# A change to a kernel

A Trainium2 kernel in raw Bass. Each change is traced through the code before it is run; then its result is given, and at the end why.

## The inputs

From the reference program:

~~~python
D_MODEL = 1024
BATCH = 1
SEQ = 256
DEPTH = 2
ATTN_WIDTH = D_MODEL // 2
RNN_WIDTH = D_MODEL - ATTN_WIDTH
DIFF_HEAD_DIM = 64
N_DIFF_HEADS = ATTN_WIDTH // (2 * DIFF_HEAD_DIM)
V_HEAD_DIM = 2 * DIFF_HEAD_DIM
ROT_DIM = DIFF_HEAD_DIM // 4
ROPE_THETA = 500000.0
LRU_BLOCK = 64
N_LRU_BLOCKS = RNN_WIDTH // LRU_BLOCK
CONV_WIDTH = 4
LRU_C = 8.0
D_FF = 4 * D_MODEL
PLE_DIM = 256
Q_BLOCK = 128
EPS = 1e-6
IN_WIDTH = 3 * ATTN_WIDTH + 2 * RNN_WIDTH
DEPTH_2 = 4
N_MIXERS = 3
N_A = (DEPTH_2 + 2) // 3
N_B = (DEPTH_2 + 1) // 3
N_C = DEPTH_2 // 3
N_HEADS = 16
HEAD_DIM = D_MODEL // N_HEADS
D_FF_2 = ((8 * D_MODEL // 3 + 127) // 128) * 128
ROT_DIM_2 = HEAD_DIM // 4
NEG = -1e30
MOBA_BLOCK = 256
MOBA_TOPK = 3
MOBA_Q_CHUNK = 32
MLA_Q_RANK = 384
MLA_KV_RANK = 256
MLA_NOPE = 64
MLA_ROPE = 32
MLA_V = 64
MLA_IN = MLA_Q_RANK + MLA_KV_RANK + MLA_ROPE
_drawn_inputs = setup_inputs
def setup_inputs(seed=0):
    out = dict(first_inputs(seed))
    for name, value in second_inputs(seed + 1).items():
        if name != "x":
            out[name + "_2"] = value
    return out
def setup_inputs(seed=0):
    import zlib
    import numpy as np
    out = dict(_drawn_inputs(seed))
    spreads = {}
    factors = {'lam_q': 3.231,
     'b_gate_a': 8.0,
     'b_gate_x': 8.0,
     'g_ple': 6.744,
     'norm_ffn1_2': 4.065,
     'norm_ffn2_2': 4.866,
     'mla_q_norm_2': 8.0,
     'mla_kv_norm_2': 8.0,
     'final_norm_2': 2.783}
    for name, (base, spread) in spreads.items():
        noise = np.random.default_rng([zlib.crc32(name.encode()), seed]).standard_normal(out[name].shape)
        drawn = base * np.exp(spread * noise) if base else spread * noise
        out[name] = __import__('jax').numpy.asarray(drawn.astype(out[name].dtype))
    for name, factor in factors.items():
        out[name] = (out[name] * factor).astype(out[name].dtype)
    return out
~~~

## The kernel

This version passes the check below. Parts that the changes do not touch are left out, as marked.

~~~python
import math
from contextlib import ExitStack
import numpy as np
import concourse.bass as bass
from concourse import mybir
P = 128
SEQ, D = 256, 1024
TT = SEQ // P
KT = D // P
CH = 2048
RAW, SPLIT = 6, 3
HALF = CH // 2
# ... lines 13 to 17 left out
HEADS, HD = 16, 64
MLA_QR, MLA_KVR, MLA_ROPE = 384, 256, 32
MLA_HD = HD + MLA_ROPE
# ... lines 21 to 27 left out
CHUNKS_MIX_A, CHUNKS_PLE = 14, 5
# ... lines 29 to 34 left out
N_NORMS = 3 * DEPTH_A + 1 + 3 * DEPTH_B + 1
# ... lines 36 to 38 left out
L_CONV, L_CONVB, L_BA, L_BX, L_LAM, L_SUB, L_END = 0, 16, 20, 24, 28, 32, 33
class Signals:
    def __init__(self, known, take):
        self.known, self.take = known, take
        self.sems, self.count, self.marks = {}, {}, {}
    def sem(self, name):
        if name not in self.sems:
            self.sems[name] = self.take(name)
            self.count[name] = 0
        return self.sems[name]
    def sig(self, name, key, by=1):
        sem = self.sem(name)
        self.count[name] += by
        assert (name, key) not in self.marks, (name, key)
        self.marks[name, key] = self.count[name]
        return sem, by
    def when(self, name, key):
        return self.sem(name), 1 if self.known is None else self.known[name, key]
# ... lines 57 to 69 left out
def write(nc, known, stream, x, pT, positions, gains, gains_T, lam_qk, lru_cols, gates, consts, out):
# ... lines 71 to 74 left out
    with ctx:
        def sb(name, shape, dt=f32):
            return ctx.enter_context(nc.sbuf_tensor(name, shape, dt))
        S = Signals(known, lambda name: ctx.enter_context(nc.semaphore(name)))
        sig, when = S.sig, S.when
# ... lines 80 to 86 left out
        big = sb("big", [P, 10256])
# ... lines 88 to 92 left out
        ropeA = sb("ropeA", [P, 2, SEQ])
# ... lines 94 to 103 left out
        def cut(at, *shape):
            n = int(np.prod(shape))
            v = big[:, at:at + n]
            if len(shape) == 2:
                return v.rearrange("p (a b) -> p a b", a=shape[0])
            if len(shape) == 3:
                return v.rearrange("p (a b c) -> p a b c", a=shape[0], b=shape[1])
            return v
        f_act, f_hid, f_gate, f_up, f_bg, f_bu, f_sum = [cut(512 * i, 512) for i in range(7)]
# ... lines 113 to 115 left out
        a_q, a_k = cut(0, 4, SEQ), cut(1024, 4, SEQ)
        a_v = cut(2048, TT, 512)
        a_gr, a_xc, a_r, a_i, a_a, a_th = [cut(3072 + 1024 * i, 4, SEQ) for i in range(6)]
        a_x = cut(9216, 4, SEQ + 3)
        a_bd = xn[:, 0, :].rearrange("p (m f) -> p m f", m=8)
        a_o = cut(5120, TT, 512)
        a_dump = cut(7168, 8, P)
        rb_cos, rb_sin = a_x[:, 0, 3:3 + SEQ], diag
        b_q, b_k, b_v = cut(0, KT, SEQ), cut(2048, KT, SEQ), cut(4096, TT, D)
        s_l, s_w = [[cut(6144 + 1536 * i + 768 * j, 2, CAUSAL) for j in range(2)] for i in range(2)]
        m_q, m_k, m_v = cut(0, HEADS, SEQ), cut(4096, HEADS, SEQ), cut(8192, TT, D)
        p_in = cut(4096, 2, SEQ)
        partner = [gain[:, 512 * j:512 * j + 512] for j in range(2)]
        m_pT = [cut(6144 + 2 * CAUSAL * i, 2, CAUSAL) for i in range(2)]
# ... lines 130 to 154 left out
        def split_lo(dve, c, j=0, i=0):
            k = c + j
            if isinstance(i, int) and k + RAW * i >= N_CHUNKS:
                return
            dve.wait_ge(hi_done, k + 1 + RAW * i)
            dve.tensor_tensor(w_lo[:, k % SPLIT, :], raw[:, k % RAW, :], w_hi[:, k % SPLIT, :],
                              ALU.subtract).then_inc(lo_done, 1)
# ... lines 162 to 277 left out
        def x_high(act, n, b):
            act.wait_ge(*when("transposed", (n, b)))
            for kt in (2 * b, 2 * b + 1):
                last = act.activation(xT[:, kt, 0, :], tb[:, b, (kt % 2) * SEQ:(kt % 2 + 1) * SEQ], ACT.Copy,
                                      scale=gain_T[:, n, kt:kt + 1])
# ... lines 283 to 286 left out
        def factor_act(act, n, kind):
            for t in range(TT):
                h_ready(act, n, t, 0)
                h_ready(act, n, t, 1)
                to = xn[:, t, :] if n != BRIDGE + 1 else cut(4096 + D * t, D)
                act.activation(to, h[:, t, :], ACT.Square, accum_out=ss[:, t:t + 1]).then_inc(*sig("sumsq", (n, t)))
            if n == BRIDGE + 1:
                for t in range(TT):
                    act.wait_ge(*when("gained", t))
                    act.activation(cut(4096 + D * (2 + t), D), xn[:, t, :], ACT.Square,
# ... lines 297 to 308 left out
        def spread(pe, n, to=tb[:, 3, 0:SEQ]):
# ... lines 310 to 315 left out
            dve.tensor_tensor(b, a, a, ALU.mult).then_inc(*sig("own", (key, "sq")))
            dve.wait_ge(*when("own", (key, "sq")))
            dve.tensor_tensor(b, b, mean, ALU.mult).then_inc(*sig("own", (key, "xm")))
            dve.wait_ge(*when("own", (key, "xm")))
            dve.tensor_scalar(b, b, -0.5, 1.5, ALU.mult, ALU.add).then_inc(*sig("own", (key, "nt")))
            dve.wait_ge(*when("own", (key, "nt")))
            dve.tensor_tensor(out_, b, a, ALU.mult).then_inc(*sig("own", (key, "rstd")))
# ... lines 323 to 332 left out
        def factor_dve(dve, n, kind):
# ... lines 334 to 338 left out
                dve.tensor_tensor(r2, first_rstd, first_rstd, ALU.mult).then_inc(*sig("own", "bridge0"))
# ... lines 340 to 342 left out
                dve.tensor_tensor(ss2, ss2, r2, ALU.mult).then_inc(*sig("own", "bridge1"))
# ... lines 344 to 346 left out
                dve.tensor_tensor(rstd, rstd, first_rstd, ALU.mult).then_inc(*sig("own", "bridge2"))
# ... lines 348 to 353 left out
            if kind == "mlp":
                dve.tensor_tensor(row_scale, rstd, rstd, ALU.mult).then_inc(*sig("own", (n, "scale")))
                dve.wait_ge(*when("own", (n, "scale")))
            if kind == "ffn":
                dve.tensor_scalar(row_scale, rstd, 0.5, None, ALU.mult).then_inc(*sig("own", (n, "scale")))
                dve.wait_ge(*when("own", (n, "scale")))
# ... lines 360 to 389 left out
        def residual(dve, n, c_last, scale=None):
            for nn in range(2):
                for t in range(TT):
# ... lines 393 to 399 left out
                    dve.scalar_tensor_tensor(hv, acc[:, 2 * t + nn, :], 1.0 if scale is None else scale[:, t:t + 1], hv,
# ... lines 401 to 478 left out
        def mlp_dve(dve, l, c, n):
# ... lines 480 to 493 left out
            with dve.Fori(0, (PAIRS_A - 1) // 3) as i:
                for j in range(3):
                    split_lo(dve, c, 2 * j + SPLIT, i)
                    hidden(j + 1, 1 + 2 * j, i)
                    split_lo(dve, c, 1 + 2 * j + SPLIT, i)
# ... lines 499 to 558 left out
        def ffn_dve(dve, f, c, n):
# ... lines 560 to 584 left out
            split_lo(dve, c, SPLIT)
            up_sum(0, 1)
            gate(0)
            split_lo(dve, c, 1 + SPLIT)
# ... lines 589 to 593 left out
            def turn(i):
                for j in range(2):
                    gate_sum(j + 1, 2 + 3 * j, i)
                    gate(j + 1, i)
                    split_lo(dve, c, 2 + 3 * j + SPLIT, i)
                    up_sum(j + 1, 3 + 3 * j, i)
                    hidden(j + 1, i)
                    split_lo(dve, c, 3 + 3 * j + SPLIT, i)
                    hidden_lo(j + 1, i)
                    if j == 0 or not (isinstance(i, int) and i == LAST_TURN):
                        split_lo(dve, c, 4 + 3 * j + SPLIT, i)
# ... lines 605 to 643 left out
        def end_act(act):
            def square(t, nn):
                h_ready(act, END, t, nn)
                part = slice(nn * 512, (nn + 1) * 512)
                return act.activation(cut(D * t + 512 * nn, 512), h[:, t, part], ACT.Square,
# ... lines 649 to 652 left out
            act.preload_act_table_set("sqrt_and_others")
# ... lines 654 to 659 left out
            for t in range(TT):
# ... lines 661 to 663 left out
                act.activation(xn[:, t, part], xn[:, t, part], ACT.Copy, scale=e_rstd[:, t:t + 1])\
# ... lines 665 to 689 left out
        def ple_act(act, l, c, n):
# ... lines 691 to 694 left out
            act.preload_act_table_set("sigmoid_and_others")
            act.wait_ge(*when("rstd", n))
            for nn in range(2):
                for t in range(TT):
# ... lines 699 to 702 left out
                    act.activation(xn[:, t, nn * 512:(nn + 1) * 512], acc[:, 2 * t + nn, :], ACT.Sigmoid,
                                   scale=rstd[:, t:t + 1]).then_inc(*sig("gate", (l, t, nn)))
            split_hi(act, c, 3 + SPLIT)
        def ple_dve(dve, l, c, n):
            dve.wait_ge(*when("p_hi", l))
            dve.tensor_tensor(cat[:, 6:8, 1, :], p_in, cat[:, 6:8, 0, :], ALU.subtract).then_inc(*sig("p_lo", l))
            for j in range(3):
                split_lo(dve, c, j + SPLIT)
# ... lines 711 to 719 left out
                    dve.tensor_tensor(g, tb[:, 2 * nn + t, :], g, ALU.mult).then_inc(*sig("own", ("ple", l, t, nn)))
# ... lines 721 to 724 left out
        def heads_out(pe, i, m, v, w):
# ... lines 726 to 728 left out
            o = [acc[HD * u:HD * u + HD, head_bank(g), at:at + SEQ] for u in range(2)]
            for u in range(2):
                hd = 2 * m + u
                pe.matmul(o[u], v[:, 0, hd * HD:(hd + 1) * HD], w(u)[:, 0:SEQ], start=True, stop=True)
            for u in range(2):
                hd = 2 * m + u
                last = pe.matmul(o[u][:, P:SEQ], v[:, 1, hd * HD:(hd + 1) * HD], w(u)[:, SEQ:CAUSAL], start=False,
# ... lines 736 to 773 left out
        def out_dve(dve, n, c):
# ... lines 775 to 781 left out
            split_lo(dve, c, 1 + SPLIT)
# ... lines 783 to 787 left out
        UNITS = KT * 2
        FED = 12
        BLOCKS = [[], [], [], [], [], [], [0, 1, 2, 3], list(range(4, 10)), list(range(10, 18))]
        def plan(turned, per_step, ahead):
            seq = []
            for e in range(3, FED):
                for u in range(UNITS):
                    if turned and u == 4 and (e - 1) % 3 == 0:
                        seq.append(("turn", e - 1))
                    seq.append(("product", e, u))
            first, rest = seq[:ahead], seq[ahead:]
            steps = []
            for p in range(HEADS // 2 + 1):
                units = rest[per_step * p:per_step * (p + 1)] + [("block", k) for k in BLOCKS[p]]
                n = -(-len(units) // 3)
                steps.append([units[0:n], units[n:2 * n], units[2 * n:]])
            return first, steps
        PLAN = {"moba": plan(True, 24, 6), "stick": plan(False, 22, 6)}
# ... lines 806 to 815 left out
        class Feed:
            def __init__(self, pe, kind, i, c, c_out):
                self.pe, self.kind, self.i, self.c, self.c_out = pe, kind, i, c, c_out
                self.first, self.steps = PLAN[kind]
# ... lines 820 to 834 left out
            def product(self, e, u, after=None):
# ... lines 836 to 846 left out
                if u == UNITS - 1:
# ... lines 848 to 862 left out
            def run(self, units):
                for unit in units:
                    if unit[0] != "turn":
                        {"product": self.product, "block": self.block}[unit[0]](*unit[1:])
            def begin(self, n):
                for u in range(UNITS):
                    self.product(0, u, x_ready(self.pe, n))
                for u in range(UNITS):
                    if u == 11:
                        spread(self.pe, n)
                    self.product(1, u)
                self.pe.wait_ge(*when("rb", n))
                for u in range(UNITS):
                    self.product(2, u)
                self.run(self.first)
            def some(self, p, part):
                self.run(self.steps[p][part])
        def shift(act, dst, bank, done):
            for a in range(0, P, HD):
                for to, of in ((a, a + HD // 2), (a + HD // 2, a)):
                    last = act.activation(dst[to:to + HD // 2, :], bank[of:of + HD // 2, :], ACT.Copy)
            last.then_inc(*sig("shifted", done))
        def take_dve(dve, kind, i, c, n, e):
            used(dve, c + e)
            by_rb(dve, two(q_or_k(e)), two(fed_bank(e)), n, e == 0,
                  HD ** -0.5 if (kind, e % 3) == ("stick", 0) else None).then_inc(*sig("taken", (i, e)))
# ... lines 889 to 893 left out
        def turn_tables(dve, i, n):
            dve.wait_ge(*when("rb", n))
            dve.tensor_tensor(ropeA[:, 0, :], rb, cst[:, C_COSM:C_COSM + SEQ], ALU.mult)
            dve.tensor_tensor(ropeA[:, 1, :], rb, cst[:, C_SINM:C_SINM + SEQ], ALU.mult).then_inc(*sig("own", ("tables", "b", i)))
            dve.wait_ge(*when("own", ("tables", "b", i)))
        def turn_dve(dve, i, c, e):
            b, r = two(q_or_k(e)), two(partner[e % 3])
            cos, sin = [ropeA[:, j, :].unsqueeze(1).to_broadcast([P, 2, SEQ]) for j in range(2)]
            dve.wait_ge(*when("shifted", (i, e)))
            dve.tensor_tensor(b, two(fed_bank(e)), cos, ALU.mult).then_inc(*sig("bank_read", (i, e)))
            dve.tensor_tensor(r, r, sin, ALU.mult).then_inc(*sig("own", ("turn", i, e)))
            dve.wait_ge(*when("own", ("turn", i, e)))
            dve.tensor_tensor(b, b, r, ALU.add).then_inc(*sig("turned", (i, e)))
        def v_take(act, i, c, e):
            used(act, c + e)
            g = e // 3
            for t in range(TT):
                last = act.activation(b_v[:, t, g * SEQ:(g + 1) * SEQ], fed_bank(e)[:, t * SEQ:(t + 1) * SEQ], ACT.Copy,
                                      scale=rstd[:, t:t + 1])
            last.then_inc(*sig("v_out", (i, g)))
        def feed_act(act, kind, i, c, c_out, units):
            for unit in units:
                if unit[0] == "product" and unit[2] == UNITS - 1:
# ... lines 917 to 925 left out
        def feed_dve(dve, kind, i, c, c_out, n, units):
            for unit in units:
                if unit[0] == "product" and unit[2] == UNITS - 1:
# ... lines 929 to 932 left out
                    if not (kind == "moba" and unit[1] == FED - 1):
                        split_lo(dve, c, unit[1] + SPLIT)
                if unit[0] == "turn":
                    turn_dve(dve, i, c, unit[1])
                if unit == ("block", 7):
                    split_lo(dve, c_out, SPLIT)
# ... lines 939 to 947 left out
        def qkv_dve(dve, kind, i, c, n):
            if kind == "moba":
                turn_tables(dve, i, n)
                split_lo(dve, c, SPLIT)
                turn_dve(dve, i, c, 0)
                turn_dve(dve, i, c, 1)
            else:
                take_dve(dve, kind, i, c, n, 0)
                split_lo(dve, c, SPLIT)
                take_dve(dve, kind, i, c, n, 1)
            split_lo(dve, c, 1 + SPLIT)
            split_lo(dve, c, 2 + SPLIT)
            feed_dve(dve, kind, i, c, c + FED, n, PLAN[kind][0])
        def of_head(buf):
            return lambda hd: buf[HD * (hd % 2):HD * (hd % 2 + 1), hd // 2, :]
        N_PAIRS = HEADS // 2
        def softmax_pe(pe, i, c_out, n, q, k, v, p_T, feed, qk_ready, v_ready):
            for p in range(N_PAIRS + 1):
                if p < N_PAIRS:
# ... lines 967 to 989 left out
                feed.some(p, 0)
                feed.some(p, 1)
# ... lines 992 to 996 left out
                feed.some(p, 2)
            out_rest(pe, i, c_out, n)
        def softmax_act(act, i, scale, p_T, joined, behind, behind_cat=None):
            for p in range(N_PAIRS + 1):
# ... lines 1001 to 1011 left out
                if p < N_PAIRS:
                    act.wait_ge(*when("top", (i, p)))
                    for u in range(2):
                        hd, dst = 2 * p + u, probs[:, 2 * (p % 2) + u, :]
                        act.activation(dst[:, 0:P], tb[:, u, 0:P], ACT.Exp, bias=nmx[:, hd, 0:1], scale=scale,
                                       accum_out=sm[:, hd, 0:1])
                        last = act.activation(dst[:, P:CAUSAL], tb[:, u, P:CAUSAL], ACT.Exp, bias=nmx[:, hd, 1:2],
                                              scale=scale, accum_out=sm[:, hd, 1:2])
                    last.then_inc(*sig("exps", (i, p)))
                for part in range(3):
                    behind(p, part)
                if p >= 2 and p % 2 == 0:
# ... lines 1024 to 1030 stand in the diff
                    dve.wait_ge(*when("scores", (i, p)))
                    dve.tensor_reduce(mx[:, pair, 0], tb[:, 0:2, 0:P], AX.X, ALU.max)
# ... lines 1033 to 1039 stand in the diff
                    dve.wait_ge(*when("own", ("rs", i, p)))
                    pr = probs[:, 2 * (p % 2):2 * (p % 2) + 2, :]
# ... lines 1042 to 1047 stand in the diff
                    cat_lo(dve, i, p // 2 - 1)
        def moba_p_T(m, u):
            return m_pT[m % 2] if u is None else m_pT[m % 2][:, u, :]
        def moba_pe(pe, i, c, n):
            feed = Feed(pe, "moba", i, c, c + FED)
            feed.begin(n)
            def qk_ready(p):
                if p % 2 == 0:
# ... lines 1056 to 1059 left out
            softmax_pe(pe, i, c + FED, n, of_head(b_q), of_head(b_k), b_v, moba_p_T, feed, qk_ready, v_ready)
        def moba_act(act, i, c, n):
            qkv_act(act, "moba", i, c, n)
            steps = PLAN["moba"][1]
            softmax_act(act, i, HD ** -0.5, moba_p_T, True,
                        lambda p, part: feed_act(act, "moba", i, c, c + FED, steps[p][part]))
            out_act(act, c + FED)
        def moba_dve(dve, i, c, n):
            qkv_dve(dve, "moba", i, c, n)
            steps = PLAN["moba"][1]
            def behind(p, part):
# ... lines 1071 to 1077 stand in the diff
        def stick_pe(pe, i, c, n):
            feed = Feed(pe, "stick", i, c, c + FED)
            feed.begin(n)
            q, k = of_head(b_q), of_head(b_k)
            for p in range(N_PAIRS + 1):
                if p < N_PAIRS:
                    if p % 2 == 0:
                        pe.wait_ge(*when("taken", (i, 3 * (p // 2) + 1)))
# ... lines 1086 to 1095 left out
                feed.some(p, 0)
# ... lines 1097 to 1110 left out
                feed.some(p, 1)
# ... lines 1112 to 1117 left out
                feed.some(p, 2)
            out_rest(pe, i, c + FED, n)
        def stick_act(act, i, c, n):
            qkv_act(act, "stick", i, c, n)
            steps = PLAN["stick"][1]
            def behind(p, part):
                feed_act(act, "stick", i, c, c + FED, steps[p][part])
            act.preload_act_table_set("natural_log_exp_and_others")
            for p in range(N_PAIRS + 1):
                if p < N_PAIRS:
# ... lines 1128 to 1133 left out
                    act.activation(e, e, ACT.Exp, scale=-1.0).then_inc(*sig("own_act", ("e", i, p)))
                    act.wait_ge(*when("own_act", ("e", i, p)))
                    act.activation(e, e, ACT.Ln, bias=1.0).then_inc(*sig("soft", (i, p)))
                behind(p, 0)
# ... lines 1138 to 1143 left out
                if p < N_PAIRS:
                    act.wait_ge(*when("keeps", (i, p)))
                    act.activation(keep_hi[:, :, :], s_l[p % 2], ACT.Copy).then_inc(*sig("keeps_hi", (i, p)))
                behind(p, 1)
                behind(p, 2)
# ... lines 1149 to 1151 left out
        def stick_dve(dve, i, c, n):
            qkv_dve(dve, "stick", i, c, n)
            steps = PLAN["stick"][1]
            def behind(p, part):
                feed_dve(dve, "stick", i, c, c + FED, n, steps[p][part])
            own_keys = strict.unsqueeze(1).unsqueeze(1).to_broadcast([P, 2, 2, P])
            for p in range(N_PAIRS + 1):
                if p < N_PAIRS:
# ... lines 1160 to 1163 left out
                    dve.scalar_tensor_tensor(L, z_banks(p), 0.0, e, ALU.max, ALU.add).then_inc(*sig("own", ("l", i, p)))
# ... lines 1165 to 1167 left out
                behind(p, 0)
                if p < N_PAIRS:
                    dve.wait_ge(*when("keeps_hi", (i, p)))
                    dve.tensor_tensor(keep_lo, L, keep_hi[:, :, :], ALU.subtract).then_inc(*sig("keeps_lo", (i, p)))
                behind(p, 1)
                behind(p, 2)
# ... lines 1174 to 1181 left out
        sq_kv, sq_q, kv_s = cut(2048, 512), cut(2560, 768), cut(3328, 512)
        lat_diag = cut(3840, SEQ)
        kr_buf = cut(9728, SEQ)
        kv_rb = flat_xn[:, 0:SEQ]
        turn_q, turn_k = ropeA[:, 0, :], cst[:, C_TURN:C_TURN + SEQ]
        LAT_FIRST = [("k", 0, 0), ("k", 0, 1), ("v", 0, 0), ("v", 0, 1), ("q", 0), ("q", 1)]
# ... lines 1188 to 1197 left out
        LAT_UNITS = [u for u in LAT_FIRST + [u for step in LAT_STEPS for part in step for u in part] if u[0] != "block"]
        LAT_BANK = {}
        for k_, unit in enumerate(LAT_UNITS):
            LAT_BANK[unit] = (3, 2, 0, 3, 2, 0)[k_] if k_ < len(LAT_FIRST) else (2, 0)[(k_ - len(LAT_FIRST)) % 2]
# ... lines 1202 to 1214 left out
        class LatFeed(Feed):
# ... lines 1216 to 1219 left out
            def run(self, units):
                for unit in units:
                    if unit[0] == "block":
                        self.block(unit[1])
                        continue
                    before = LAT_BEFORE[unit]
                    if before is not None:
                        lat_free(self.pe, self.i, before)
                    elif LAT_BANK[unit] == 0:
                        self.pe.wait_ge(*when("kr_in", self.i))
                        self.pe.wait_ge(*when("q_lo", (self.i, 0)))
                        self.pe.wait_ge(*when("lat_sq", (self.i, 1)))
                    {"q": self.q, "k": self.k, "v": self.v}[unit[0]](unit, *unit[1:])
            def some(self, p, part):
                self.run(LAT_STEPS[p][part])
# ... lines 1235 to 1282 left out
        def lat_act(act, i, c, units):
            for unit in units:
                if unit[0] == "q" and unit[1] in (2, 5):
                    split_hi(act, c, UP_Q[Q_ENDS[unit[1]]] + SPLIT)
                if unit[0] == "k":
# ... lines 1288 to 1290 left out
                    for u in range(2):
                        last = act.activation(m_k[0:HD, at_ + u:at_ + u + 3:2, :], two(lat_bank(unit)[HD * u:HD * u + HD, :]), ACT.Copy)
# ... lines 1293 to 1311 left out
        def lat_dve(dve, i, c, units):
            for unit in units:
                if unit[0] == "q":
                    lat_take(dve, i, c, unit[1])
                    if unit[1] in (2, 5):
                        split_lo(dve, c, UP_Q[Q_ENDS[unit[1]]] + SPLIT)
                if unit[0] == "v" and unit[2] == 1:
                    split_lo(dve, c, UP_KV[unit[1]] + SPLIT)
# ... lines 1320 to 1332 left out
        def mla_pe(pe, i, c, n):
# ... lines 1334 to 1339 left out
            for u, _ in enumerate(columns_by_steps(pe, c + 2, lambda f: acc[:, 1, f * SEQ:(f + 1) * SEQ], 2, KT, SEQ)):
                if u == 1:
                    lat_spread(pe, i, 0)
                if u == 8:
                    pe.wait_ge(*when("rb", n))
                    pe.wait_ge(*when("kr_terms", i))
                    pe.matmul(tb[:, 3, 0:SEQ], fold, kr_buf, start=True, stop=True).then_inc(*sig("kr_sum", i))
# ... lines 1347 to 1355 stand in the diff
                    pe.wait_ge(*when("k_taken", (i, p // 4, p % 4 // 2)))
                if p % 4 == 0:
                    pe.wait_ge(*when("k_rope", (i, p // 4)))
            def v_ready(m):
                if m % 4 == 0:
                    pe.wait_ge(*when("v_out", (i, m // 4, 1)))
            softmax_pe(pe, i, c + W_O, n, lambda hd: m_q[:, hd, :], lambda hd: m_k[:, hd, :], m_v,
                       lambda m, u: l_pT[u], feed, qk_ready, v_ready)
        def mla_act(act, i, c, n):
# ... lines 1365 to 1367 left out
            def q_hi(j, src):
                act.activation(q_T[:, j, 0, :], src, ACT.Copy, scale=gain_T[:, N_NORMS, 2 + j:3 + j])
# ... lines 1370 to 1380 left out
            for j in range(2):
                act.activation(kv_T[:, j, 0, :], kv_s[:, j * SEQ:(j + 1) * SEQ], ACT.Copy,
                               scale=gain_T[:, N_NORMS, j:j + 1]).then_inc(*sig("kv_hi", (i, j)))
# ... lines 1384 to 1388 left out
            lat_act(act, i, c, LAT_FIRST[0:1])
            root(1)
            lat_act(act, i, c, LAT_FIRST[1:2])
            split_hi(act, c, 2 + SPLIT)
            lat_act(act, i, c, LAT_FIRST[2:])
# ... lines 1394 to 1397 left out
        def mla_dve(dve, i, c, n):
# ... lines 1399 to 1403 left out
                dve.tensor_tensor(raw_ss, tb[:, k, 0:2], rstd2, ALU.mult).then_inc(*sig("own", ("lat_ss", i, k)))
# ... lines 1405 to 1407 left out
                dve.tensor_tensor(rk, s8[5][:, two_], rstd, ALU.mult).then_inc(*sig("own", ("lat_rk", i, k)))
# ... lines 1409 to 1416 left out
            dve.tensor_tensor(rstd2, rstd, rstd, ALU.mult).then_inc(*sig("own", ("rstd2", i)))
            dve.wait_ge(*when("own", ("rstd2", i)))
            stats(0)
            split_lo(dve, c, SPLIT)
# ... lines 1421 to 1435 left out
            split_lo(dve, c, 1 + SPLIT)
# ... lines 1437 to 1442 left out
            split_lo(dve, c, 2 + SPLIT)
            dve.wait_ge(*when("tables", i))
            lat_dve(dve, i, c, LAT_FIRST[4:])
            lat_dve(dve, i, c, LAT_FIRST[2:4])
            def behind(p, part):
                if (p, part) in ((5, 0), (7, 0)):
                    split_lo(dve, c, (UP_Q[2] if p == 5 else W_O) + SPLIT)
                if part == 1:
                    lat_dve(dve, i, c, LAT_STEPS[p][0] + LAT_STEPS[p][1])
            softmax_dve(dve, i, MLA_HD ** -0.5,
                        behind)
            out_dve(dve, n, c + W_O)
        X0, X1, G0, Q0, K0, G1, Q1, K1, V0, V1, Y0, Y1, O0, O1 = range(CHUNKS_MIX_A)
        A_DST = {X0: a_x, X1: a_x, G0: a_gr, G1: a_gr, Q0: a_q, Q1: a_q, K0: a_k, K1: a_k}
        A_BANK = {X0: tb[:, 0, :], X1: tb[:, 1, :], G0: tb[:, 2, :], Q0: tb[:, 3, :], K0: acc[:, 0, :], G1: acc[:, 1, :],
# ... lines 1458 to 1469 left out
        def mix_a_pe(pe, l, c, n):
            def product(j, between={}, after=None):
# ... lines 1472 to 1483 left out
            def scores(hd):
                q, k = [[b[HD * u:HD * u + HD, hd, :] for u in range(2)] for b in (a_q, a_k)]
# ... lines 1486 to 1524 left out
            product(X0, after=x_ready(pe, n))
            product(X1, {8: lambda: spread(pe, n)} if l == 0 else {}, after=second_half if l == 0 else None)
            product(G0, {2: lambda: spread(pe, n)} if l else {})
            pe.wait_ge(*when("rb", n))
            product(Q0)
            if l == 0:
                pe.wait_ge(*when("const_in", 0))
            product(K0, {7: lambda: rotate(Q0)})
# ... lines 1533 to 1539 left out
            rotate(K0)
            product(G1)
# ... lines 1542 to 1544 left out
            pe.wait_ge(*when("turned", ("a", l, Q0)))
            pe.wait_ge(*when("turned", ("a", l, K0)))
            scores(0)
            product(Q1)
            pe.wait_ge(*when("exps", ("a", l, 0)))
            scores(1)
            pe.wait_ge(*when("a_taken", (l, G0)))
            turn_weights(0)
            pe.wait_ge(*when("a_taken", (l, G1)))
            product(K1, {3: lambda: rotate(Q1)})
# ... lines 1555 to 1577 left out
        def mix_a_act(act, l, c, n):
# ... lines 1579 to 1582 left out
            def exps(hd):
# ... lines 1584 to 1586 left out
                for u in range(2):
                    m, dst = 2 * hd + u, probs[:, 2 * (hd % 2) + u, :]
                    act.activation(dst[:, 0:P], tb[:, u, 0:P], ACT.Exp, bias=nmx[:, m, 0:1], scale=HD ** -0.5,
                                   accum_out=sm[:, m, 0:1])
                    last = act.activation(dst[:, P:CAUSAL], tb[:, u, P:CAUSAL], ACT.Exp, bias=nmx[:, m, 1:2],
                                          scale=HD ** -0.5, accum_out=sm[:, m, 1:2])
# ... lines 1593 to 1598 left out
            def values(j):
                used(act, c + j)
                g = j - V0
                for t in range(TT):
                    last = act.activation(a_v[:, t, g * SEQ:(g + 1) * SEQ], A_BANK[j][:, t * SEQ:(t + 1) * SEQ], ACT.Copy,
                                          scale=rstd[:, t:t + 1])
# ... lines 1605 to 1615 left out
            def cat_high(g):
                act.wait_ge(*when("o_T", (l, g)))
                act.activation(cat[:, 2 * g:2 * g + 2, 0, :], two(tb[:, g, :]), ACT.Copy, scale=par[:, L_SUB:L_END])\
                   .then_inc(*sig("cat_hi", ("a", l, g)))
            def first_tap(t):
                act.wait_ge(*when("a_taken", (l, X0 if t < 2 else X1)))
                act.activation(a_xc[:, t, :], a_x[:, t, 0:SEQ], ACT.Identity, bias=par[:, L_CONVB + t:L_CONVB + t + 1],
                               scale=par[:, L_CONV + t:L_CONV + t + 1]).then_inc(*sig("tap", (l, t)))
            if l:
                split_hi(act, c, X0 + SPLIT)
            spread_act(act, n, "mix_a")
            if l == 0:
                split_hi(act, c, X1 + SPLIT)
# ... lines 1629 to 1635 stand in the diff
                split_hi(act, c, X1 + SPLIT)
# ... lines 1637 to 1642 stand in the diff
            for t in range(4):
                act.activation(a_r[:, t, :], r_bank(t), ACT.Sigmoid,
                               bias=par[:, L_BA + t:L_BA + t + 1]).then_inc(*sig("own_act", ("r", l, t)))
            act.wait_ge(*when("gates", (l, 1)))
            for t in range(4):
                last = act.activation(a_i[:, t, :], i_bank(t), ACT.Sigmoid, bias=par[:, L_BX + t:L_BX + t + 1])
            last.then_inc(*sig("gate_sig", l))
            act.wait_ge(*when("own_act", ("r", l, 3)))
            act.wait_ge(*when("factors", 0))
            for t in range(4):
                act.activation(a_a[:, t, :], a_r[:, t, :], ACT.Exp, scale=sp8n[:, 4 * l + t:4 * l + t + 1])
                last = act.activation(a_th[:, t, :], a_r[:, t, :], ACT.Tanh, scale=sp8[:, 4 * l + t:4 * l + t + 1])
# ... lines 1655 to 1662 left out
            act.wait_ge(*when("a_taken", (l, G0)))
# ... lines 1664 to 1693 left out
        def mix_a_dve(dve, l, c, n):
            par = lru_par[:, l, :]
            def take(j):
                used(dve, c + j)
                by_rb(dve, a_dst(j), two(A_BANK[j]), n, j == X0).then_inc(*sig("a_taken", (l, j)))
# ... lines 1699 to 1713 left out
            def stats(hd):
# ... lines 1715 to 1717 left out
                dve.tensor_reduce(mx[:, pair, 1], tb[:, 0:2, P:CAUSAL], AX.X, ALU.max).then_inc(*sig("own", ("mx", "a", l, hd)))
                dve.wait_ge(*when("own", ("mx", "a", l, hd)))
                dve.tensor_scalar(nmx[:, pair, :], mx[:, pair, :], -(HD ** -0.5), None, ALU.mult).then_inc(*sig("top", ("a", l, hd)))
# ... lines 1721 to 1754 left out
            if l:
                split_lo(dve, c, X0 + SPLIT)
            take(X0)
            take(X1)
            conv(0)
            conv(1)
            split_lo(dve, c, X1 + SPLIT)
            conv(2)
            conv(3)
            if l == 0:
                dve.wait_ge(*when("const_in", 0))
                dve.tensor_copy(bfc[:, 0, :], ident)
# ... lines 1767 to 1782 stand in the diff
            stats(0)
            dve.wait_ge(*when("decay", l))
            dve.scalar_tensor_tensor(a_th[:, :, :], a_r[:, :, :], 1.0, a_th[:, :, :], ALU.add, ALU.mult).then_inc(*sig("lru_m", l))
            if l == 0:
                dve.wait_ge(*when("factors", 0))
            weights(0)
            split_lo(dve, c, G1 + SPLIT)
# ... lines 1790 to 1792 left out
            dve.tensor_tensor(a_i[:, :, :], a_i[:, :, :], a_th[:, :, :], ALU.mult).then_inc(*sig("own", ("b", l)))
# ... lines 1794 to 1800 left out
            split_lo(dve, c, Q1 + SPLIT)
            take_head(0)
            split_lo(dve, c, K1 + SPLIT)
# ... lines 1804 to 1817 left out
            split_lo(dve, c, V0 + SPLIT)
            weights(3)
            sub_mean(0)
            split_lo(dve, c, V1 + SPLIT)
            take_head(2)
            sub_norm(0)
            take_head(3)
            split_lo(dve, c, Y0 + SPLIT)
            cat_low(0)
            sub_mean(1)
            sub_norm(1)
            cat_low(1)
# ... lines 1830 to 1844 stand in the diff
                steps[0] += 1
                ins.then_inc(*sig("own_pool", (part, steps[0])))
                pool.wait_ge(*when("own_pool", (part, steps[0])))
            return own
        def start_dots(pool):
            own = in_turn(pool, "dots")
# ... lines 1851 to 1858 stand in the diff
                n_ //= 2
            pool.tensor_tensor(dots.unsqueeze(2), terms[:, :, 0:1], terms[:, :, 1:2], ALU.add).then_inc(*sig("dots", 0))
            lam_of = lru_par[:, :, L_LAM:L_SUB]
            over, under = [t8.rearrange("p (l t) -> p l t", l=2) for t8 in (t8a, t8b)]
            own(pool.tensor_scalar(over, lam_of, 0.0, None, ALU.max))
            own(pool.tensor_scalar(under, lam_of, 0.0, None, ALU.min))
            pool.tensor_tensor(t8a, t8a, t8b, ALU.subtract).then_inc(*sig("lam_abs", 0))
# ... lines 1866 to 1880 left out
        def start_angles(pool):
# ... lines 1882 to 1884 left out
            ang, turns, angc, tmp = cut(1024, SEQ), cut(1280, SEQ), cut(1536, SEQ), cut(1792, SEQ)
            own(pool.tensor_copy(ang, ropeA[:, 1, :].bitcast(mybir.dt.int32)))
# ... lines 1887 to 1900 left out
            pool.tensor_scalar(angc, tmp, -1.0, math.pi / 2, ALU.mult, ALU.add).then_inc(*sig("angle", 0))
# ... lines 1902 to 1906 left out
        hi_done, lo_done, chunk_used = S.sem("hi_done"), S.sem("lo_done"), S.sem("chunk_used")
# ... lines 1908 to 1934 left out
                    sp.wait_ge(*when("end_half", 0))
                sp.dma_start(out[t * P:(t + 1) * P, :], xn[:, t, :]).then_inc(*sig("stored", t, 16))
            sp.wait_ge(*when("stored", TT - 1))
        @block.gpsimd
        def _(pool):
            pool.memset(a_x[:, :, 0:3], 0.0).then_inc(*sig("zeroed", "x"))
            pool.wait_ge(*when("half_in", 0))
# ... lines 1942 to 1948 stand in the diff
                if kind == "mix_a":
                    pool.wait_ge(*when("sumsq", (n, 1)))
                    pool.dma_start(a_bd, gates[l, :, :]).then_inc(*sig("gates_in", l, 16))
                    if l == 0:
                        start_factors(pool)
                if n == BRIDGE + 1:
                    pool.wait_ge(*when("gain_in", BRIDGE))
# ... lines 1956 to 1963 left out
                if kind == "ple":
                    pool.wait_ge(*when("h_new", (n - 1, 1, 1)))
                    pool.dma_start(p_in, pT[l, :, :, :]).then_inc(*sig("p_in", l, 16))
                    if l == DEPTH_A - 1:
                        pool.dma_start(gain[:, :], gains[0, :].partition_broadcast(P)).then_inc(*sig("gain_in", BRIDGE, 16))
                if kind == "mla":
                    pool.wait_ge(*when("kr_done", l))
                    for g in range(2):
                        pool.tensor_copy(m_k[HD:P, 8 * g:8 * g + 8, :],
                                         kr_buf[HD:P, :].unsqueeze(1).to_broadcast([P - HD, 8, SEQ]))\
                            .then_inc(*sig("k_rope", (l, g)))
                    pool.wait_ge(*when("h_new", (n + 1, 1, 1)))
                    pool.dma_start(gain[:, :], gains[1, :].partition_broadcast(P)).then_inc(*sig("gain_in", N_NORMS - 1, 16))
# ... lines 1977 to 1990 left out
        def _(act):
            act.dma_start(cst[:, 0:C_ROT], consts[:, 0:C_ROT]).then_inc(*sig("ident_in", 0, 16))
            act.dma_start(gain_T[:, :, :], gains_T).then_inc(*sig("gain_T_in", 0, 16))
            act.preload_act_table_set("sqrt_and_others")
# ... lines 1995 to 2023 left out
        def _(dve):
            dve.memset(warm, 0.0).then_inc(*sig("warm", 0))
            last_kind = None
            for kind, l, c, n in PHASES:
                if n == 0:
# ... lines 2029 to 2041 left out
                    split_lo(dve, 2)
                    split_lo(dve, 3)
                elif kind != "end":
                    norm_dve(dve, n, last_kind)
                    if last_kind not in ("ffn", "mlp"):
                        split_lo(dve, c, -2 + SPLIT)
                    else:
                        dve.wait_ge(lo_done, c - 1 + SPLIT)
                    if kind != "mlp":
                        split_lo(dve, c, -1 + SPLIT)
                if kind == "mlp":
                    split_lo(dve, c, -1 + SPLIT)
# ... lines 2054 to 2067 left out
def constants():
# ... lines 2069 to 2071 left out
    half_ = HD // 8
    for h0 in (0, HD):
# ... lines 2074 to 2077 left out
    c[:, C_FOLD:C_FOLD + P] = (k >= HD) & (m >= HD) & (k % MLA_ROPE == m % MLA_ROPE)
# ... lines 2079 to 2084 left out
    r = HD // 4
# ... lines 2086 to 2088 left out
    for f in (0, HD):
        for half_ in range(2):
            c[f + half_ * (r // 2):f + (half_ + 1) * (r // 2), C_FREQ] = inv
            rows_ = slice(f + half_ * (HD // 2), f + half_ * (HD // 2) + r // 2)
# ... lines 2093 to 2096 left out
    c[:HD, C_TURN:C_TURN + SEQ] = 1.0
    c[HD:, C_TURN:C_TURN + SEQ] = np.concatenate([np.cos(ang), np.cos(ang), -np.sin(ang), np.sin(ang)])
# ... lines 2099 to 2103 left out
def partners_apart(w):
    at, half_ = np.arange(HD), HD // 8
    at[half_:2 * half_], at[HD // 2:HD // 2 + half_] = at[HD // 2:HD // 2 + half_].copy(), at[half_:2 * half_].copy()
    return w.reshape(w.shape[0], -1, HD)[:, :, at].reshape(w.shape)
# ... lines 2108 to 2112 left out
def lay_stream(a):
# ... lines 2114 to 2131 left out
    for i in range(DEPTH_B):
        swiglu("ffn1", i)
        kind = MIXERS[i]
        if kind == "mla":
# ... lines 2136 to 2141 left out
            uq = np.concatenate([uq, uq[..., HD:][..., swap]], -1).transpose(1, 2, 0, 3).reshape(P, 3, CH)
            up_q = [uq[:, j] for j in range(3)]
            ukv = a["mla_w_ukv_2"][0].reshape(MLA_KVR, HEADS, 2, HD).transpose(0, 2, 1, 3)
# ... lines 2145 to 2160 left out
def lay_out(a):
# ... lines 2162 to 2170 left out
    for l in range(DEPTH_A):
# ... lines 2172 to 2175 left out
        for m, name in enumerate(("w_gate_a", "w_gate_x")):
            for g in range(8):
                o = HD * (g % 2)
                bd[o:o + HD, 4 * m + g // 2, o:o + HD] = a[name][l][g]
        gates.append(bd.reshape(P, 8 * P))
    p = a["p"][:, 0]
    return {
# ... lines 2183 to 2188 left out
        "lam_qk": np.concatenate([a["lam_q"].reshape(-1), a["lam_k"].reshape(-1)]),
# ... lines 2190 to 2193 left out
def kernel(**inputs):
    import concourse.bacc as bacc
    from concourse.bass_utils import run_bass_kernel_spmd as run
# ... lines 2197 to 2204 left out
    r = run(nc, [{"in_" + k: v for k, v in arrays.items()}], core_ids=[0])
    return r.results[0]["out"].reshape(1, SEQ, D)
~~~

## The check

Each version is built for the chip and then run in the instruction-level simulator with its race detector on. The run must end, and the outputs must be finite and agree with the reference within bounds. A version can fail by a data race, a semaphore race, a deadlock, NaN or inf, wrong values, a read of memory that it has not written, or a refusal by the build. The simulator fills memory that was never written with NaN and refuses most reads of bytes that still belong to an earlier tile. The race detector takes semaphore waits and drains, with what follows from them, as order. Queue order serves between TensorE's matmuls and transposes, except in the row-tile case below; on another engine it does not order a compute instruction's write after an earlier compute instruction's read, whatever the distance. It also counts as data races, when nothing orders them, two engines on one PSUM bank and 32-partition quadrant, reads included; two matmuls from different row tiles of one tiling mode into one bank and quadrant; and two Pool instructions in which different Q7 cores both read or both write the same 16 partitions, the cores being counted from each operand's start partition. A wait on an engine's compute instruction covers its earlier compute instructions. Most reads of SBUF or PSUM bytes last written under another tensor's name are refused, padding included.

## Change 1, to the kernel above

~~~diff
--- before.py
+++ after.py
@@ -1024,7 +1024,7 @@
                     cat_hi(act, i, p // 2 - 1)
                     if behind_cat is not None:
                         behind_cat(p)
-        def softmax_dve(dve, i, scale, behind):
+        def softmax_dve(dve, i, scale, behind, weights_first=()):
             for p in range(N_PAIRS + 1):
                 if p < N_PAIRS:
                     pair = slice(2 * p, 2 * p + 2)
@@ -1033,7 +1033,8 @@
                     dve.tensor_reduce(mx[:, pair, 1], tb[:, 0:2, P:CAUSAL], AX.X, ALU.max).then_inc(*sig("own", ("mx", i, p)))
                     dve.wait_ge(*when("own", ("mx", i, p)))
                     dve.tensor_scalar(nmx[:, pair, :], mx[:, pair, :], -scale, None, ALU.mult).then_inc(*sig("top", (i, p)))
-                behind(p, 0)
+                if p not in weights_first:
+                    behind(p, 0)
                 if p < N_PAIRS:
                     dve.wait_ge(*when("exps", (i, p)))
                     dve.reciprocal(rs[:, pair, :], sm[:, pair, :]).then_inc(*sig("own", ("rs", i, p)))
@@ -1042,6 +1043,8 @@
                     dve.tensor_tensor(pr[:, :, 0:P], pr[:, :, 0:P], rs[:, pair, 0:1].to_broadcast([P, 2, P]), ALU.mult)
                     dve.tensor_tensor(pr[:, :, P:CAUSAL], pr[:, :, P:CAUSAL], rs[:, pair, 1:2].to_broadcast([P, 2, SEQ]),
                                       ALU.mult).then_inc(*sig("weights", (i, p)))
+                if p in weights_first:
+                    behind(p, 0)
                 behind(p, 1)
                 behind(p, 2)
                 if p >= 2 and p % 2 == 0:
@@ -1071,7 +1074,9 @@
                 if (p, part) == (6, 1):
                     split_lo(dve, c, FED - 1 + SPLIT)
                 feed_dve(dve, "moba", i, c, c + FED, n, steps[p][part])
-            softmax_dve(dve, i, HD ** -0.5, behind)
+            key_turns = [p for p in range(N_PAIRS) if any(u[0] == "product" and u[2] == UNITS - 1 and u[1] % 3 == 1
+                                                          for u in steps[p][0])]
+            softmax_dve(dve, i, HD ** -0.5, behind, key_turns)
             out_dve(dve, n, c + FED)
         def z_banks(p):
             return tb[:, 2 * (p % 2):2 * (p % 2) + 2, 0:CAUSAL]
@@ -1347,9 +1352,9 @@
             feed = LatFeed(pe, i, c)
             feed.run(LAT_FIRST[0:1])
             lat_sum(pe, i, 1, [sq_q[:, j * SEQ:(j + 1) * SEQ] for j in range(3)])
-            feed.run(LAT_FIRST[1:5])
+            feed.run(LAT_FIRST[1:4])
             lat_spread(pe, i, 1)
-            feed.run(LAT_FIRST[5:])
+            feed.run(LAT_FIRST[4:])
             def qk_ready(p):
                 pe.wait_ge(*when("pair_taken", (i, p)))
                 if p % 2 == 0:
@@ -1629,7 +1634,6 @@
                 act.wait_ge(*when("cols_in", 0))
                 for t in range(4):
                     first_tap(t)
-                start_act(act)
             else:
                 for t in range(4):
                     first_tap(t)
@@ -1637,6 +1641,8 @@
             split_hi(act, c, G0 + SPLIT)
             raw_copy(Q0)
             split_hi(act, c, Q0 + SPLIT)
+            if l == 0:
+                start_act(act)
             raw_copy(K0)
             split_hi(act, c, K0 + SPLIT)
             act.wait_ge(*when("gates", (l, 0)))
@@ -1767,16 +1773,23 @@
                 dve.tensor_copy(tri_r[:, :], tri)
                 dve.tensor_copy(bfc[:, 1, :], cst[:, C_CAUSNEG:C_CAUSNEG + P])
                 dve.tensor_copy(bfc[:, 2, :], cst[:, C_STRNEG:C_STRNEG + P]).then_inc(*sig("masks", 0))
+                take(G0)
+                split_lo(dve, c, G0 + SPLIT)
+                split_lo(dve, c, Q0 + SPLIT)
                 dve.wait_ge(*when("sines", 0))
             dve.tensor_tensor(rb_cos, rb, ropeA[:, 0, :], ALU.mult)
             dve.tensor_tensor(rb_sin, rb, ropeA[:, 1, :], ALU.mult).then_inc(*sig("own", ("tables", l)))
             dve.wait_ge(*when("own", ("tables", l)))
-            take(G0)
-            split_lo(dve, c, G0 + SPLIT)
+            if l:
+                take(G0)
+                split_lo(dve, c, G0 + SPLIT)
             turn(Q0)
-            split_lo(dve, c, Q0 + SPLIT)
-            split_lo(dve, c, K0 + SPLIT)
+            if l:
+                split_lo(dve, c, Q0 + SPLIT)
+                split_lo(dve, c, K0 + SPLIT)
             turn(K0)
+            if l == 0:
+                split_lo(dve, c, K0 + SPLIT)
             dve.wait_ge(*when("gate_sig", l))
             dve.tensor_tensor(a_i[:, :, :], a_i[:, :, :], a_xc[:, :, :], ALU.mult).then_inc(*sig("own", ("ix", l)))
             take(G1)
@@ -1830,15 +1843,16 @@
             split_lo(dve, c, Y1 + SPLIT)
             residual(dve, n, c + O1)
         def start_act(act):
+            act.wait_ge(*when("angle", 0))
+            act.activation(ropeA[:, 1, :], cut(1024, SEQ), ACT.Sin)
+            act.activation(ropeA[:, 0, :], cut(1536, SEQ), ACT.Sin).then_inc(*sig("sines", 0))
+            act.preload_act_table_set("natural_log_exp_and_others")
             act.wait_ge(*when("dots", 0))
             act.activation(dexp, dots, ACT.Exp).then_inc(*sig("dexp", 0))
             act.wait_ge(*when("lam_abs", 0))
             act.activation(t8b, t8a, ACT.Exp, scale=-1.0).then_inc(*sig("own_act", "st0"))
             act.wait_ge(*when("own_act", "st0"))
             act.activation(t8b, t8b, ACT.Ln, bias=1.0).then_inc(*sig("lam_ln", 0))
-            act.wait_ge(*when("angle", 0))
-            act.activation(ropeA[:, 1, :], cut(1024, SEQ), ACT.Sin)
-            act.activation(ropeA[:, 0, :], cut(1536, SEQ), ACT.Sin).then_inc(*sig("sines", 0))
         def in_turn(pool, part):
             steps = [0]
             def own(ins):
@@ -1851,8 +1865,8 @@
             pool.wait_ge(*when("cols_in", 0))
             pool.wait_ge(*when("lam_in", 0))
             pool.wait_ge(*when("gain_T_in", 0))
-            prod = cut(512, 256)
-            own(pool.tensor_tensor(prod, cut(0, 256), cut(256, 256), ALU.mult))
+            prod = cut(7680, 256)
+            own(pool.tensor_tensor(prod, cut(7168, 256), cut(7424, 256), ALU.mult))
             terms, n_ = prod.rearrange("p (a d) -> p a d", a=4), HD // 2
             while n_ > 1:
                 own(pool.tensor_tensor(terms[:, :, 0:n_], terms[:, :, 0:n_], terms[:, :, n_:2 * n_], ALU.add))
@@ -1942,7 +1956,7 @@
             pool.dma_start(ropeA[:, 1, :].bitcast(mybir.dt.int32), positions.partition_broadcast(P)).then_inc(*sig("places_in", 0, 16))
             pool.wait_ge(raw_full[1], 16)
             pool.dma_start(lru_par[:, :, :], lru_cols).then_inc(*sig("cols_in", 0, 16))
-            pool.dma_start(cut(0, 512), lam_qk.partition_broadcast(P)).then_inc(*sig("lam_in", 0, 16))
+            pool.dma_start(cut(7168, 512), lam_qk.partition_broadcast(P)).then_inc(*sig("lam_in", 0, 16))
             start_angles(pool)
             start_dots(pool)
             for kind, l, c, n in PHASES:
~~~

### Trace

1. The hunks in order:
 - `softmax_dve` gains `weights_first`. For those p, `behind(p, 0)` runs after the two probability multiplies; it touches `w_lo`, `partner`, `b_k`, and the fed banks.
 - `moba_dve` computes `key_turns` and passes it.
 - `mla_pe` issues `lat_spread(pe, i, 1)` before unit `("q", 0)` instead of between `q0` and `q1`.
 - `mix_a_act` at l == 0 moves `start_act` from before `split_hi(G0 + SPLIT)` to after `split_hi(Q0 + SPLIT)`.
 - `mix_a_dve` at l == 0 puts `take(G0)` and two `split_lo` calls before the `sines` wait, and the K0 split after `turn(K0)`.
 - `start_act` does the two Sins first, then a table preload, then Exp and Ln.
 - `start_dots` and the lam DMA move from `big` columns 0..767 to 7168..7935.

2. `key_turns` by count. `plan(True, 24, 6)` lists 9 × 16 products plus 3 turns, 147 entries, and the first 6 go to `begin`. Product e=4 ends at index 32, so 26 in `rest`: step 1, position 2, n = 8, part 0. Product e=7 ends at 81, so 75: step 3, position 3, part 0. Product e=10 ends at 130, so 124: step 5, which holds 21 units with n = 7, position 4, part 0. The list is [1, 3, 5]. Every p still runs `behind(p, 0)` exactly once, before part 1, so the order of `split_lo` and of the turns among themselves is unchanged.

3. Can the Vector engine hang at `when("exps", (i, 1))` with the key turn still unissued? ScalarE in trip p waits `top (i, p)`, does the Exps, signals `exps`, and only then calls `behind(p, part)`. The Vector engine signals `top` before the wait. ScalarE reaches trip 1 after its own `behind(0, *)`, whose Vector counterparts are already issued. On PE, product 5 starts in step 1 part 0 after turn 3, which is index 20, so 14 in `rest`, step 0. Product 6 starts at 43, step 1 part 2; if it waits for the bank of e=4, the turn needs only `exps (i, 1)`, whose scores PE issues before `feed.some(1, 0)`. The key of e=4 is first needed by the scores of pair 2. No cycle closes in the printed lines. ScalarE lines 1001 to 1011 are left out.

4. Does the move lose an order on data? `rs[:, pair]` is distinct per pair, and the multiplies still follow `own ("rs", i, p)`. `probs` is written by ScalarE for this p and the multiplies follow `exps`. `turn_dve` keeps its waits on `shifted` and on `own ("turn", i, e)`. `tb[:, 0:2]` is not touched by the moved part. MLA passes no list, so it is unchanged there.

5. MLA. `LAT_BANK` gives k00 bank 3, k01 bank 2, v00 bank 0, v01 bank 3, q0 bank 2, q1 bank 0. Could the earlier spread wait for something that needs q0? `lat_dve(LAT_FIRST[4:])` takes q0 only after `when("tables", i)`. ScalarE runs `root(1)` after unit k00, before k01, and PE has issued `lat_sum(pe, i, 1, ...)` after k00. No printed producer before the spread depends on q0, and q0 and q1 keep their order and their `LAT_BEFORE` waits. The spread's bank and its waits are in left-out lines, so a clash with v01 cannot be settled here; no printed line shows one.

6. Layer 0 order on ScalarE: taps, `split_hi(5)`, `raw_copy(Q0)`, `split_hi(6)`, `start_act`, `raw_copy(K0)`, `split_hi(7)` (relative chunks). On the Vector engine: `take(G0)`, `split_lo` 5 and 6, then `sines`. `split_lo` 6 waits `hi_done` past chunk 6, which ScalarE supplies before `start_act`; that rests on PE product Q0, whose chunk 3 was split at the start. PE then runs K0 with `rotate(Q0)` inside, and `raw_copy(Q0)` now comes earlier. `start_act` waits only on Pool's `angle`, `dots`, `lam_abs`, which precede Pool's PHASES loop. Then `raw_copy(K0)`, `rotate(K0)`, `turn(K0)`, `split_lo` 7. PE asks for Q1 (chunk 6) after the turned waits and K1 (chunk 7) later. G1 uses chunk 5, already split. The `lo_done` order 4, 5, 6, 7, 8 stays. No deadlock follows.

7. `raw_copy(K0)` and the Sin reads. The Sins read `big` 1024..1279 and 1536..1791, inside `a_k` = 1024..2047. If the left-out `raw_copy` writes there, ScalarE queue order does not serve for a write after a read. Before, `rotate(Q0)` inside product K0 waited on `raw_copy(Q0)`, later than the Sins; that path is gone, since `raw_copy(Q0)` now precedes them. Is there another? `start_act` now has the Sins before the Exp that signals `own_act "st0"`, and then `act.wait_ge(*when("own_act", "st0"))`. A wait on an engine's compute instruction covers its earlier compute instructions, so the Sins are complete before `raw_copy(K0)`. The suspicion closes on that wait.

8. Vector writes into `a_q` and `a_k`. `turn(K0)` overwrites the angle columns after `sines`, which follows both Sins, and those waited on `angle`, Pool's last angle op. `sines` no longer implies `dots`, so the old lam columns 0..767 would have met writes to `a_q` 0..1023. The lam DMA, `prod` and its reads have all moved: DMA 7168..7679, operands 7168 and 7424, product 7680..7935. All three agree.

9. New place of lam: 7168..7935 lies in `a_a` (7168..8191) and `a_dump`. The printed writer of `a_a` is ScalarE's `act.activation(a_a[:, t, :], a_r..., ACT.Exp` after `start_act`, which waited on `dots`, Pool's last access there. `a_i` ends at 7167, so its Sigmoid does not overlap. `a_dump` serves head statistics, whose lines are left out. Whether the left-out conv, turn or `raw_copy` uses these columns as scratch is not shown. The reads are preceded by the `lam_in` wait.

10. Rope tables. `rb_cos` overwrites `a_x[:, 0, 3:]`. The ScalarE taps precede `sines` as before. The first wait after the conv reads is not weakened, since `take(G0)` and the splits add waits. `take(G0)` needs `rb` and bank 2, writes `a_gr` 3072 up, and does not use the tables. `turn(Q0)` follows `own ("tables", l)` directly. Removing the two splits between the turns drops only `hi_done` waits, and those follow ScalarE and PE work, not `turn(Q0)`.

11. Activation tables. The Trainium skill on ScalarE says a load is placed before every activation that needs one, and that one set holds both exp and ln. The added preload names that set, after the Sins; the string is already used in `stick_act`. `lam_ln` and `dexp` come later, and their consumers reach them through `factors`; Pool issues the gates DMA before `start_factors`, so PE's gate matmuls are not held.

12. Weighing. No printed path fails. The riskiest new access is `raw_copy(K0)` over the angle columns, closed by the `st0` wait now after the Sins; next are the lam columns in `a_a`, closed by ScalarE's `dots` wait. What remains is the unseen bank of the MLA spread and scratch use of 7168..7935; either would show as a data race. The forecast is a pass.

Verdict before the run: it passes the check (chance of passing: 75 in 100).

### Result

The version passed the check.

## Why change 1 passed

A near version failed with a data race:

~~~text
RaceCondition: Single-core race (core 0)
WRITE(big) without proper synchronization with prior op WRITE(big) that updates lam_in to 16, but this WRITE only waited on lam_in >= 0. The prior op is SDMA packets on SWDGE queue 0 (qPoolDynamic) engines 0,1,2,3,4,5,6,7,8,9,10,11,12,13,14,15 (#2 on engine 0).
Prior Instruction I-144 :  PL DMACopy out=[dt.float32@big_set:[[10256, 128], [1, 512]]] in=[dt.float32@in_lam_qk_set:[[0, 128], [1, 512]]] queue=qPoolDynamic mode=Copy oob_is_err=True cce_op=AluOpType.bypass single_packet=False ant_dge_precooked=False  update:S[lam_in]+=16
[cut]
~~~

From that version to this one:

~~~diff
--- before.py
+++ after.py
@@ -1866,6 +1866,6 @@
             pool.wait_ge(*when("lam_in", 0))
             pool.wait_ge(*when("gain_T_in", 0))
-            prod = cut(512, 256)
-            own(pool.tensor_tensor(prod, cut(0, 256), cut(256, 256), ALU.mult))
+            prod = cut(7680, 256)
+            own(pool.tensor_tensor(prod, cut(7168, 256), cut(7424, 256), ALU.mult))
             terms, n_ = prod.rearrange("p (a d) -> p a d", a=4), HD // 2
             while n_ > 1:
@@ -1957,5 +1957,5 @@
             pool.wait_ge(raw_full[1], 16)
             pool.dma_start(lru_par[:, :, :], lru_cols).then_inc(*sig("cols_in", 0, 16))
-            pool.dma_start(cut(0, 512), lam_qk.partition_broadcast(P)).then_inc(*sig("lam_in", 0, 16))
+            pool.dma_start(cut(7168, 512), lam_qk.partition_broadcast(P)).then_inc(*sig("lam_in", 0, 16))
             start_angles(pool)
             start_dots(pool)
~~~

The easiest place to break was the memory that holds `lam_qk`. In this version `start_act` signals `sines` after waiting only for `angle`, and Pool runs `start_angles` before `start_dots`, whose first instructions wait on `lam_in`. So neither `sines`, nor anything ScalarE issues before the wait on `dots`, shows that the load has landed.

The near version still loaded into `cut(0, 512)`, which is the first half of `a_q` (columns 0 to 1023). Its message names a write to `big` that "only waited on lam_in >= 0" against the DMA whose output is 512 columns. The second writer's instruction is cut. It is likely one of the `a_q` writers: the turn of Q0 after `sines`, or `raw_copy(Q0)`, now issued before `start_act`; both bodies are left out. The kernel before the change was protected because `start_act` came first and waited on `dots` ahead of `sines`.

With `cut(7168, 512)` and `prod = cut(7680, 256)` the columns lie in `a_a`. Its printed writer is ScalarE's Exp, issued after `act.wait_ge(*when("dots", 0))`, and `dots` follows Pool's `lam_in` wait and every read of `prod`. The deciding rule, from the check and message, is that only waits and drains, with what follows from them, order a compute instruction's write after a DMA.

On a chip. No chip run of this version is shown, and a pass in the simulator leaves that open.

The trace in hindsight. The forecast was right. Steps 8 and 9 decided it: step 8 saw that `sines` "no longer implies `dots`" and that the old columns would meet writes to `a_q`, which the near version's message fits; step 9 closed the new columns by the `dots` wait.

Step 6 is false in "waits only on Pool's `angle`, `dots`, `lam_abs`": `start_act` also waits on its own `own_act` `"st0"`, which step 7 uses. Step 3 is likewise too narrow in "the turn needs only `exps (i, 1)`": `turn_dve` also waits on `shifted`, as step 4 says.

Step 2's [1, 3, 5] recounts correctly. Steps 3, 5, 7, 8, 9 and 10 rest partly on left-out bodies: bank reuse, `lat_spread`, `raw_copy`, `turn`, conv and the use of `a_dump`. The pass settles, for the simulator, the doubts about the spread's bank and scratch use of 7168 to 7935.

To carry over. When a wait is moved so that a signal is raised earlier, list what that signal used to imply, and check every buffer, DMA destinations included, that was reused under that implication. If a buffer is moved instead, check that the first writer of its new place still follows the wait that covers its last read.
